# A change to a kernel

A Trainium2 kernel in Tile. Each change is traced through the code before it is run; then its result is given, and at the end why.

## The inputs

From the reference program:

~~~python
D_MODEL = 2048
BATCH = 1
SEQ = 1024
DEPTH = 2
POOL_WIDTH = D_MODEL // 2
POOL_WINDOWS = (2, 4, 8, 16)
POOL_GROUP = POOL_WIDTH // len(POOL_WINDOWS)
DIFF_WIDTH = D_MODEL // 2
DIFF_HEAD_DIM = 64
DIFF_HEADS = DIFF_WIDTH // (2 * DIFF_HEAD_DIM)
AB_WIDTH = POOL_WIDTH + DIFF_WIDTH
AB_IN = POOL_WIDTH + 3 * DIFF_WIDTH + AB_WIDTH
FOURIER_WIDTH = D_MODEL
FOURIER_GROUPS = 4
FOURIER_GROUP = FOURIER_WIDTH // FOURIER_GROUPS
C_IN = 2 * FOURIER_WIDTH
Q_BLOCK = 128
NORM_EPS = 1e-6
N_AB_LAYERS = (DEPTH + 1) // 2
N_C_LAYERS = DEPTH // 2
kernel_name = "hybrid_pool_diffattn_fourier_encoder"
_first_inputs = setup_inputs
~~~

The reference program's inputs, by name, type and shape:

~~~text
x: float32 [1, 1024, 2048]
c: float32 [1, 2048]
norm_w: float32 [2, 2048]
ada_w: float32 [2, 2048, 6144]
ada_b: float32 [2, 6144]
w_in_ab: float32 [1, 2048, 6144]
w_pool: float32 [1, 4, 256, 256]
pool_scale: float32 [1, 1024]
q_norm_w: float32 [1, 64]
k_norm_w: float32 [1, 64]
lambda_q1: float32 [1, 64]
lambda_k1: float32 [1, 64]
lambda_q2: float32 [1, 64]
lambda_k2: float32 [1, 64]
subln_w: float32 [1, 128]
w_out_ab: float32 [1, 2048, 2048]
w_in_c: float32 [1, 2048, 4096]
w_fourier: float32 [1, 4, 512, 512]
w_out_c: float32 [1, 2048, 2048]
~~~

## The kernel

This version passes the check below. Parts that the changes do not touch are left out, as marked.

~~~python
from contextlib import ExitStack
import numpy as np
import concourse.bass as bass
import concourse.tile as tile
from concourse import mybir
from concourse.masks import make_identity
from concourse._compat import with_exitstack
F32 = mybir.dt.float32
F32R = mybir.dt.float32r
I32 = mybir.dt.int32
AF = mybir.ActivationFunctionType
ALU = mybir.AluOpType
PSUM = bass.MemoryType.PSUM
DRAM = bass.MemoryType.DRAM
D = 2048
S = 1024
KT = 16
ADA_BUFS, T_BUFS = 3, 5
YA = 7
AHEAD = {2: 6, 5: 8, 7: 10, 9: 12, 12: 14}
BESIDE = 14
HEADS = 8
EPS = 1e-6
WINDOWS = (2, 4, 8, 16)
LAMBDA_INIT = 0.8 - 0.6
NP = 516
SEG = 258
AB_HALF = (36, 37, 38)
AB_START = (32, 33, 34, 35)
AB_ORDER = (35, 0, 1, 39, 2, 3, 4, 5, 6, 7) + tuple(
    t for j in range(8) for t in (8 + j, 16 + j, 24 + j)) + tuple(range(40, 48))
C_C, C_NW, C_AB, C_PS, C_QW, C_KW, C_SUB, C_LAM = 0, 16, 48, 144, 152, 153, 154, 155
N_COLS = 159
@with_exitstack
def encoder_trunk_kernel(ctx, tc, xT, cols, ada_ss, ada_rest, ab_half, ab_mid, ab_tail, ab_start, ab_rest, w_pool, ab_out,
                         c_start, c_gate, c_u, w4ab, w4mid, o_start, c_out,
                         t_edge, t_dist, t_cosc, t_sinc, t_alt, t_cosp, t_sinp, t_altp, out,
                         stop=99, dbg=None):
    nc = tc.nc
    P = 128
    def finish(**t):
        for n in t:
            if dbg and n in dbg:
                nc.sync.dma_start(dbg[n], t[n])
    dr = ctx.enter_context(tc.tile_pool(name="dr", bufs=1, space=DRAM))
    def scratch(name, shape):
        return dr.tile(shape, F32, name=name, tag=name)
    ya_d = scratch("ya_d", [8, P, S])
    ga_d = scratch("ga_d", [8, P, S])
    q_d = scratch("q_d", [HEADS, 4, P, 4, 256])
    k_d = scratch("k_d", [HEADS, P, 2, S])
    v_d = scratch("v_d", [HEADS, P, 2, S])
    gb_d = scratch("gb_d", [HEADS, P, S])
    xp_d = scratch("xp_d", [KT, P, S])
    yb_d = scratch("yb_d", [HEADS, P, S])
    x1_d = scratch("x1_d", [KT, P, S])
    sg_d = scratch("sg_d", [KT, P, S])
    heo_d = scratch("heo_d", [KT, P, S])
    m1_d = scratch("m1_d", [4, 2, P, 2, 2, 512])
    m1x_d = scratch("m1x_d", [4, P, 2, 512])
    yc_d = scratch("yc_d", [KT, P, S])
    yae_d = scratch("yae_d", [KT, P, NP])
    cst = ctx.enter_context(tc.tile_pool(name="cst", bufs=1))
    def const(name, shape, dt=F32):
        return cst.tile(shape, dt, name=name, tag=name)
    col = const("col", [P, N_COLS])
    nc.sync.dma_start(col, cols)
    edge = const("edge", [P, 4, 16])
    nc.sync.dma_start(edge, t_edge)
    ident = const("ident", [P, P])
    make_identity(nc, ident)
    ones = const("ones", [P, P])
    nc.vector.memset(ones, 1.0)
    ones_r = const("ones_r", [P, P], F32R)
    nc.vector.tensor_copy(ones_r, ones)
    blk_r = const("blk_r", [P, P], F32R)
    nc.vector.tensor_scalar(out=blk_r, in0=ones, scalar1=0.0, scalar2=None, op0=ALU.mult)
    for r in (slice(0, 64), slice(64, 128)):
        nc.vector.tensor_copy(blk_r[r, r], ones[r, r])
    eps_c = const("eps_c", [P, 1])
    nc.vector.memset(eps_c, EPS)
    shift = [const(f"shift{i}", [P, KT]) for i in range(2)]
    scale = [const(f"scale{i}", [P, KT]) for i in range(2)]
    gate = [const(f"gate{i}", [P, KT]) for i in range(2)]
    nc.scalar.preload_act_table_set("natural_log_exp_and_others")
    cact = const("cact", [P, KT])
    nc.scalar.activation(cact, col[:, C_C:C_C + 16], AF.Exp, scale=-1.0)
    nc.vector.tensor_scalar(out=cact, in0=cact, scalar1=1.0, scalar2=None, op0=ALU.add)
    nc.vector.reciprocal(out=cact, in_=cact)
    nc.vector.tensor_tensor(out=cact, in0=cact, in1=col[:, C_C:C_C + 16], op=ALU.mult)
    qw = const("qw", [P, HEADS])
    for h in range(HEADS):
        nc.vector.tensor_scalar(out=qw[:, h:h + 1], in0=col[:, C_QW:C_QW + 1],
                                scalar1=2.0 ** (h + 1 - 3), scalar2=None, op0=ALU.mult)
    subw = const("subw", [P, 1])
    nc.vector.tensor_scalar(out=subw, in0=col[:, C_SUB:C_SUB + 1], scalar1=1.0 - LAMBDA_INIT,
                            scalar2=None, op0=ALU.mult)
    neglam = const("neglam", [P, 1])
    wp = ctx.enter_context(tc.tile_pool(name="wp", bufs=3))
    py = ctx.enter_context(tc.tile_pool(name="py", bufs=16))
    def split(src, hi, lo, eng):
        nc.scalar.copy(hi, src)
        eng.tensor_tensor(out=lo, in0=src, in1=hi.bitcast(F32), op=ALU.subtract)
    def split_w(src, eng):
        n = src.shape[-1]
        wh = wp.tile([P, NP], F32R, name="wh", tag="wh")
        wl = wp.tile([P, NP], F32R, name="wl", tag="wl")
        split(src, wh[:, :n], wl[:, :n], eng)
        return wh, wl
    def load_w(src, eng=None):
        raw = wp.tile([P, 2, src.shape[-1]], F32, name="raw", tag="raw")
        nc.sync.dma_start(raw, src)
        for u in range(2):
            yield split_w(raw[:, u], eng or nc.gpsimd)
    H0, H1 = slice(0, 512), slice(512, 1024)
    PASSES = ((0, 0), (1, 0), (0, 1))
    def mm_k(ps, w, a, first, last, halves=(H0, H1), passes=PASSES):
        for i, j in passes:
            for hs in halves:
                nc.tensor.matmul(ps[:, hs], lhsT=w[i], rhs=a[j][:, hs],
                                 start=(first and i + j == 0), stop=(last and j == 1))
    def side_by_side(ps, w, a, first, last, halves, order=range(4)):
        for passes in (PASSES[:2], PASSES[2:]):
            for m in order[:len(ps)]:
                mm_k(ps[m], cols_of(w, m), a, first, last, halves[m], passes)
    def cols_of(w, j):
        return [p[:, 128 * j:128 * j + 128] for p in w]
    def stream(src, order=range(KT // 2)):
        for kc in order:
            for u, w in enumerate(load_w(src[kc])):
                yield 2 * kc + u, w
    def start_tiles(ps, weights, act, halves=((H0, H1),) * 4, ahead={}, first=True, count=KT):
        for n, (k, w) in enumerate(weights):
            a = act(k)
            side_by_side(ps, w, a, first and n == 0, n == count - 1, halves)
            if k in ahead:
                act(ahead[k])
    def m_tile(ps, chunks, act, halves=(H0, H1), first=True, last=True):
        k, k_n = 0, sum(src.shape[-1] // 64 for src in chunks)
        for src in chunks:
            for w in load_w(src):
                for j in range(src.shape[-1] // 128):
                    mm_k(ps, cols_of(w, j), act[k], first and k == 0, last and k == k_n - 1, halves)
                    k += 1
    class Halves:
        def __init__(self, *t):
            self.t = t
        def __getitem__(self, key):
            return self.t[key[1] is H1]
    def rsqrt_piece(r0, w, sums, count, hs):
        nc.scalar.activation(r0[:, hs], sums[:, hs], AF.Ln, bias=eps_c, scale=1.0 / count)
        nc.scalar.activation(r0[:, hs], r0[:, hs], AF.Exp, scale=-0.5)
        nc.scalar.activation(w[:, hs], r0[:, hs], AF.Square)
        nc.vector.scalar_tensor_tensor(out=w[:, hs], in0=sums[:, hs], scalar=count * EPS, in1=w[:, hs],
                                       op0=ALU.add, op1=ALU.mult)
        nc.vector.tensor_scalar(out=w[:, hs], in0=w[:, hs], scalar1=-0.5 / count, scalar2=1.5,
                                op0=ALU.mult, op1=ALU.add)
        nc.vector.tensor_tensor(out=r0[:, hs], in0=r0[:, hs], in1=w[:, hs], op=ALU.mult)
    def rsqrt_mean(pool, sums, count, tag="t"):
        r0 = pool.tile([P, S], F32, name="r0", tag=tag)
        w = pool.tile([P, S], F32, name="w", tag=tag)
        for hs in (H0, H1) if isinstance(sums, Halves) else (slice(0, S),):
            rsqrt_piece(r0, w, sums, count, hs)
        return r0
    def ada_chunk(acc, w, kc):
        for u in range(2):
            k, a = 2 * kc + u, acc[u % len(acc)]
            if k < len(acc):
                nc.vector.tensor_scalar(out=a, in0=w[:, u], scalar1=cact[:, k:k + 1], scalar2=None,
                                        op0=ALU.mult)
            else:
                nc.vector.scalar_tensor_tensor(out=a, in0=w[:, u], scalar=cact[:, k:k + 1],
                                               in1=a, op0=ALU.mult, op1=ALU.add)
    def column(pst, acc):
        for b in range(4):
            nc.tensor.matmul(pst[:, b:b + 1], lhsT=acc[:, 128 * b:128 * b + 128], rhs=ones[:, 0:1],
                             start=True, stop=True)
    def set_shift(i, k, n, pst):
        o = C_AB + 48 * i + k
        nc.vector.tensor_tensor(out=shift[i][:, k:k + n], in0=pst, in1=col[:, o:o + n], op=ALU.add)
    def set_scale(i, k, n, pst):
        o = C_AB + 48 * i + 16 + k
        s = scale[i][:, k:k + n]
        nc.vector.tensor_tensor(out=s, in0=pst, in1=col[:, o:o + n], op=ALU.add)
        nc.vector.scalar_tensor_tensor(out=s, in0=s, scalar=1.0,
                                       in1=col[:, C_NW + 16 * i + k:C_NW + 16 * i + k + n],
                                       op0=ALU.add, op1=ALU.mult)
    def set_gate(i, k, n, pst):
        o = C_AB + 48 * i + 32 + k
        nc.vector.tensor_tensor(out=gate[i][:, k:k + n], in0=pst, in1=col[:, o:o + n], op=ALU.add)
    px = ExitStack()
    pz = px.enter_context(tc.tile_pool(name="pz", bufs=16, reuse_waits="tile"))
    st, psx = ExitStack(), ExitStack()
    psp = psx.enter_context(tc.tile_pool(name="ps0", bufs=3, space=PSUM))
    sp = st.enter_context(tc.tile_pool(name="start", bufs=T_BUFS))
    nw_b = col[:, C_AB + 16:C_AB + 32]
    nc.vector.scalar_tensor_tensor(out=nw_b, in0=nw_b, scalar=1.0,
                                   in1=col[:, C_NW:C_NW + 16], op0=ALU.add, op1=ALU.mult)
    hs_r = [None] * KT
    ps = Halves(*[psp.tile([P, 512], F32, name="ps", tag="ps") for _ in range(2)])
    xs = []
    for k in range(KT):
        x = pz.tile([P, S], F32, name="x", tag="z")
        nc.sync.dma_start(x, xT[k])
        xs.append(x)
        sq = sp.tile([P, S], F32, name="sq", tag="t")
        nc.scalar.activation(sq, x, AF.Square)
        for hs in (H0, H1):
            nc.tensor.matmul(ps[:, hs], lhsT=ones, rhs=sq[:, hs], start=(k == 0), stop=(k == KT - 1))
    def ada_of(G):
        acc = [sp.tile([P, 512], F32, name=f"acc{i}", tag=f"acc{i}", bufs=2) for i in range(2)]
        for kc in range(8):
            w = sp.tile([P, 2, 512], F32, name="w", tag="ada", bufs=ADA_BUFS)
            nc.sync.dma_start(w, ada_ss[G, kc])
            ada_chunk(acc, w, kc)
        return acc[0], nc.vector.tensor_tensor(out=acc[0], in0=acc[0], in1=acc[1], op=ALU.add)
    ada0 = ada_of(0)
    with tc.issue_after(ada0[1].ins):
        rstd = rsqrt_mean(sp, ps, D)
    lam2 = const("lam2", [P, 2])
    for i in range(2):
        nc.vector.tensor_tensor(out=lam2[:, i:i + 1], in0=col[:, C_LAM + 2 * i:C_LAM + 2 * i + 1],
                                in1=col[:, C_LAM + 2 * i + 1:C_LAM + 2 * i + 2], op=ALU.mult)
    ps = psp.tile([P, 512], F32, name="col", tag="col", bufs=1)
    nc.tensor.matmul(ps[:, 0:2], lhsT=ones, rhs=lam2, start=True, stop=True)
    nc.scalar.activation(lam2, ps[:, 0:2], AF.Exp)
    nc.vector.tensor_tensor(out=neglam, in0=lam2[:, 1:2], in1=lam2[:, 0:1], op=ALU.subtract)
    nc.vector.tensor_scalar(out=neglam, in0=neglam, scalar1=-LAMBDA_INIT, scalar2=None, op0=ALU.add)
    def h_piece(k, x, hf, hh, hl, i, eng, mul, hs):
        mul.tensor_tensor(out=hf[:, hs], in0=x[:, hs], in1=rstd[:, hs], op=ALU.mult)
        for dst in (hh, hf):
            nc.scalar.activation(dst[:, hs], hf[:, hs], AF.Identity, scale=scale[i][:, k:k + 1],
                                 bias=shift[i][:, k:k + 1])
        eng.tensor_tensor(out=hl[:, hs], in0=hf[:, hs], in1=hh.bitcast(F32)[:, hs], op=ALU.subtract)
    def make_h(k, x, hf, i, pool, tag, eng, mul):
        hh = pool.tile([P, S], F32R, name="hh", tag=tag)
        hl = pool.tile([P, S], F32R, name="hl", tag=tag)
        h_piece(k, x, hf, hh, hl, i, eng, mul, slice(0, S))
        hs_r[k] = (hh, hl)
    def h_of(k):
        if hs_r[k] is None:
            G = k // 2
            acc, _ = ada0 if G == 0 else ada_of(G)
            pst = psp.tile([P, 512], F32, name="col", tag="col", bufs=1)
            column(pst, acc)
            for kk in (2 * G, 2 * G + 1):
                nc.scalar.activation(scale[0][:, kk:kk + 1], pst[:, 2 + kk % 2:3 + kk % 2], AF.Identity,
                                     scale=col[:, C_NW + kk:C_NW + kk + 1], bias=nw_b[:, kk:kk + 1])
                nc.scalar.activation(shift[0][:, kk:kk + 1], pst[:, kk % 2:1 + kk % 2], AF.Identity,
                                     bias=col[:, C_AB + kk:C_AB + kk + 1])
                hf = sp.tile([P, S], F32, name="hf", tag="t")
                make_h(kk, xs[kk], hf, 0, *((py, "y") if kk < 8 else (pz, "z")), nc.gpsimd,
                       nc.gpsimd if kk % 2 else nc.vector)
        return hs_r[k]
    def silu_out(dst, src, n=S):
        y = sp.tile([P, S], F32, name="sg", tag="t")
        nc.scalar.activation(y[:, :n], src, AF.Silu)
        nc.sync.dma_start(dst, y[:, :n])
    acc_ps = [psp.tile([P, S], F32, name="ps", tag="ps") for _ in AB_HALF]
    start_tiles(acc_ps, stream(ab_half, range(3)), h_of, ahead={0: 2, 2: 4}, count=6)
    parts = []
    for ps in acc_ps:
        parts.append(sp.tile([P, S], F32, name="part", tag="part", bufs=3))
        nc.scalar.copy(parts[-1], ps)
    acc_ps = [psp.tile([P, S], F32, name="ps", tag="ps") for _ in range(3)]
    acc_ps.append(psp.tile([P, 512], F32, name="psh", tag="psh", bufs=1))
    start_tiles(acc_ps, stream(ab_start), h_of, ((H0, H1),) * 3 + ((H0,),), AHEAD)
    for t, ps in zip(AB_START[:3], acc_ps):
        silu_out(ga_d[t - 32], ps)
    silu_out(ga_d[AB_START[3] - 32, :, H0], acc_ps[3], 512)
    for i, t in enumerate(AB_HALF):
        ps = psp.tile([P, S], F32, name="ps", tag="ps")
        m_tile(ps, [ab_mid[i], ab_tail[i]], hs_r[6:])
        nc.vector.tensor_tensor(out=parts[i], in0=ps, in1=parts[i], op=ALU.add)
        silu_out(ga_d[t - 32], parts[i])
    st.close()
    psx.close()
    pw = ExitStack()
    wk = pw.enter_context(tc.tile_pool(name="wk1", bufs=4, side="right", reuse_waits="tile"))
    def ada_work():
        for G in range(16):
            acc = wk.tile([P, 512], F32, name="acc", tag="acc", bufs=1)
            for kc in range(8):
                w = wk.tile([P, 2, 512], F32, name="adaw", tag="ada", bufs=2)
                nc.sync.dma_start(w, ada_rest[G, kc])
                ada_chunk([acc], w, kc)
                if kc % 3 == 2:
                    yield
            pst = psp.tile([P, S], F32, name="aux", tag="aux")
            column(pst, acc)
            part, k = G // 4, 4 * (G % 4)
            ((lambda *a: set_gate(0, *a)), (lambda *a: set_shift(1, *a)),
             (lambda *a: set_scale(1, *a)), (lambda *a: set_gate(1, *a)))[part](k, 4, pst[:, 0:4])
            yield
    pooled = {}
    def open_u(ps):
        u = wk.tile([P, 1040], F32, name="u", tag="t")
        nc.vector.memset(u[:, 0:8], 0.0)
        nc.vector.memset(u[:, 1032:1040], 0.0)
        nc.scalar.copy(u[:, 8:1032], ps)
        return u
    def evac_u(t, u):
        g, w = t // 2, WINDOWS[t // 2]
        s2 = wk.tile([P, 1040], F32, name="s2", tag="s2", bufs=1)
        nc.gpsimd.tensor_tensor(out=s2[:, 1:1039], in0=u[:, 0:1038], in1=u[:, 1:1039], op=ALU.add)
        win = s2
        if w >= 4:
            s4 = wk.tile([P, 1040], F32, name="s4", tag="t")
            nc.vector.tensor_tensor(out=s4[:, 2:1038], in0=s2[:, 1:1037], in1=s2[:, 3:1039], op=ALU.add)
            win = s4
        if w >= 8:
            nc.gpsimd.tensor_tensor(out=s2[:, 4:1036], in0=s4[:, 2:1034], in1=s4[:, 6:1038], op=ALU.add)
            win = s2
        if w >= 16:
            nc.vector.tensor_tensor(out=s4[:, 8:1032], in0=s2[:, 4:1028], in1=s2[:, 12:1036], op=ALU.add)
            win = s4
        p = wk.tile([P, S], F32, name="p", tag="t")
        nc.vector.scalar_tensor_tensor(out=p, in0=win[:, 8:1032], scalar=1.0 / w, in1=u[:, 8:1032],
                                       op0=ALU.mult, op1=ALU.subtract)
        for a, e in ((0, 0), (1016, 8)):
            nc.vector.tensor_tensor(out=p[:, a:a + 8], in0=win[:, 8 + a:16 + a],
                                    in1=edge[:, g, e:e + 8], op=ALU.mult)
            nc.vector.tensor_tensor(out=p[:, a:a + 8], in0=p[:, a:a + 8], in1=u[:, 8 + a:16 + a],
                                    op=ALU.subtract)
        ph = wk.tile([P, S], F32R, name="ph", tag="sh", bufs=2)
        pl = wk.tile([P, S], F32R, name="pl", tag="sl", bufs=2)
        split(p, ph, pl, nc.gpsimd)
        pooled[t] = (ph, pl)
        if t % 2 == 0:
            return None
        def product():
            raw = wk.tile([P, 512], F32, name="rp", tag="ada", bufs=2)
            nc.sync.dma_start(raw, w_pool[g])
            w = [wk.tile([P, 512], F32R, name=f"wpl{i}", tag=f"wpl{i}", bufs=1) for i in range(2)]
            split(raw, *w, nc.gpsimd)
            for d in range(2):
                y = wk.tile([P, S], F32, name="ga", tag="t")
                nc.sync.dma_start(y, ga_d[2 * g + d])
                po = psp.tile([P, S], F32, name="aux", tag="aux")
                for k in range(2):
                    mm_k(po, cols_of(w, 2 * k + d), pooled[t - 1 + k], k == 0, k == 1)
                c = C_PS + 2 * g + d
                nc.vector.scalar_tensor_tensor(out=y, in0=po, scalar=col[:, c:c + 1], in1=y,
                                               op0=ALU.mult, op1=ALU.mult)
                nc.sync.dma_start(ya_d[2 * g + d], y)
        return product
    def evac_qk(ps, w_col, store):
        sq = wk.tile([P, S], F32, name="sq", tag="t")
        nc.scalar.activation(sq, ps, AF.Square)
        sh = wk.tile([P, S], F32R, name="sh", tag="sh", bufs=2)
        sl = wk.tile([P, S], F32R, name="sl", tag="sl", bufs=2)
        split(sq, sh, sl, nc.vector)
        pn = psp.tile([P, S], F32, name="aux", tag="aux")
        for n, part in enumerate((sh, sl)):
            for hs in (H0, H1):
                nc.tensor.matmul(pn[:, hs], lhsT=blk_r, rhs=part[:, hs], start=(n == 0), stop=(n == 1))
        r = rsqrt_mean(wk, pn, 64)
        nc.vector.scalar_tensor_tensor(out=r, in0=ps, scalar=w_col, in1=r, op0=ALU.mult, op1=ALU.mult)
        sh = wk.tile([P, S], F32R, name="sh", tag="sh", bufs=2)
        sl = wk.tile([P, S], F32R, name="sl", tag="sl", bufs=2)
        split(r, sh, sl, nc.gpsimd)
        store(sh.bitcast(F32), sl.bitcast(F32))
    def store_q(h):
        def f(hi, lo):
            for j in range(2):
                for n, part in enumerate((hi, lo)):
                    for r in range(2):
                        nc.sync.dma_start(
                            q_d[h, :, 64 * r:64 * r + 64, 2 * j + n].rearrange("a p c -> p a c"),
                            part[64 * j:64 * j + 64].rearrange("p (a c) -> p a c", a=4))
        return f
    def store_k(h):
        def f(hi, lo):
            for j in range(2):
                for n, part in enumerate((hi, lo)):
                    nc.sync.dma_start(k_d[h, 64 * n:64 * n + 64, j], part[64 * j:64 * j + 64])
        return f
    def evac_v(h, ps):
        v = wk.tile([P, S], F32, name="v", tag="t")
        nc.scalar.copy(v, ps)
        pv = psp.tile([P, S], F32, name="aux", tag="aux")
        for t in range(8):
            nc.tensor.transpose(pv[:, 128 * t:128 * t + 128], v[:, 128 * t:128 * t + 128], ident)
        sh = wk.tile([P, S], F32R, name="sh", tag="sh", bufs=2)
        sl = wk.tile([P, S], F32R, name="sl", tag="sl", bufs=2)
        split(pv, sh, sl, nc.vector)
        nc.sync.dma_start(v_d[h, :, 0], sh.bitcast(F32))
        nc.sync.dma_start(v_d[h, :, 1], sl.bitcast(F32))
    last_silu = []
    def evac(t, ps):
        if t < 8:
            return evac_u(t, open_u(ps))
        if t < 16:
            evac_qk(ps, qw[:, t - 8:t - 7], store_q(t - 8))
        elif t < 24:
            evac_qk(ps, col[:, C_KW:C_KW + 1], store_k(t - 16))
        elif t < 32:
            evac_v(t - 24, ps)
        else:
            y = wk.tile([P, S], F32, name="sg", tag="t")
            last_silu[:] = [nc.scalar.activation(y, ps, AF.Silu).ins]
            nc.sync.dma_start(ga_d[t - 32] if t < 40 else gb_d[t - 40], y)
    psx = ExitStack()
    psp = psx.enter_context(tc.tile_pool(name="ps1", bufs=2, space=PSUM, reuse_waits="tile"))
    p2 = ExitStack()
    def head_load(h):
        kk = []
        for j in range(2):
            kk.append(pa.tile([P, S], F32R, name="k", tag="k", bufs=3))
            nc.gpsimd.dma_start(kk[j], k_d[h, :, j])
        return kk
    def q_load(h, pr):
        q = pa.tile([P, 4, 256], F32R, name="q", tag="q")
        nc.gpsimd.dma_start(q, q_d[h, pr])
        return q
    units = []
    def new_unit(u):
        h, t = divmod(u, 8)
        unit = dict(h=h, t=t, s=[], sm=pa.tile([P, 8], F32, name="sm", tag="sm", bufs=6))
        unit["k"] = head_load(h) if t == 0 else units[-1]["k"]
        unit["q"] = q_load(h, t // 2) if t % 2 == 0 else units[-1]["q"]
        units.append(unit)
    ada_it, later = ada_work(), None
    for n, t in enumerate(AB_ORDER):
        if t == 40:
            for _ in ada_it:
                pass
            pw.close()
            pa = p2.enter_context(tc.tile_pool(name="att1", bufs=2, side="right", reuse_waits="tile"))
            wk = pw.enter_context(tc.tile_pool(name="wk1b", bufs=3, side="right", reuse_waits="tile"))
        ps = psp.tile([P, S], F32, name="ps", tag="ps" if n else "aux")
        if n == 0:
            m_tile(ps, [ab_rest[n, 0], ab_rest[n, 1]], hs_r, (H1,))
            y = wk.tile([P, S], F32, name="sg", tag="t")
            nc.scalar.activation(y[:, 0:512], ps[:, H1], AF.Silu)
            nc.sync.dma_start(ga_d[t - 32, :, H1], y[:, 0:512])
        else:
            m_tile(ps, [ab_rest[n, 0], ab_rest[n, 1]], hs_r)
# ... lines 439 to 441 left out
        if t == 43:
            dist = pa.tile([P, 1920], F32, name="dist", tag="dist", bufs=1)
# ... lines 444 to 456 left out
    pb = px.enter_context(tc.tile_pool(name="att2", bufs=2, reuse_waits="tile"))
    pd = px.enter_context(tc.tile_pool(name="att0", bufs=2, side="right", reuse_waits="tile"))
    psx = ExitStack()
    psa = psx.enter_context(tc.tile_pool(name="ps2", bufs=1, space=PSUM, reuse_waits="tile"))
    def load_y(keep, ktag, pool, src, tag, eng=None):
        t = pool.tile([P, S], F32, name="yt", tag=tag)
        nc.sync.dma_start(t, src)
        yh = keep.tile([P, S], F32R, name="yh", tag=ktag)
        yl = keep.tile([P, S], F32R, name="yl", tag=ktag)
        split(t, yh, yl, eng or nc.gpsimd)
        return yh, yl
    def out_a():
        for m in range(BESIDE):
            w2 = list(load_w(ab_out[m, 0]))
            x = pd.tile([P, S], F32, name="xo", tag="xo", bufs=1)
            nc.sync.dma_start(x, xT[m])
            for hs in (H0, H1):
                po = psa.tile([P, 512], F32, name="po", tag="po", bufs=1)
# ... lines 475 to 485 left out
    def scores(unit, j):
        off = 896 - 128 * unit["t"]
        tq, sm = unit["t"] % 2, unit["sm"]
        pq = psa.tile([P, S], F32, name="pq", tag="pq", bufs=2)
# ... lines 490 to 493 left out
        e = pb.tile([P, S], F32, name=f"s{j}", tag=f"s{j}", bufs=3 - j)
# ... lines 495 to 506 left out
    def turn(unit, b):
        tq, a = unit["t"] % 2, unit["s"][0]
        qs = slice(128 * tq, 128 * tq + 128)
        pt = psa.tile([P, 4, P], F32, name="pt", tag="pt", bufs=2)
        for i in range(4):
            kt = 4 * b + i
            nc.tensor.transpose(pt[:, i], a[:, 128 * kt:128 * kt + 128], ident)
        split(pt, unit["th"][:, 4 * b:4 * b + 4, qs], unit["tl"][:, 4 * b:4 * b + 4, qs], nc.vector)
    def values(unit, b):
        if b == 0:
            unit["po"] = psa.tile([P, 256], F32, name="pav", tag="pav", bufs=1)
# ... lines 518 to 527 left out
    def head_norm(h, oc):
        sq = pd.tile([P, S], F32, name="sqo", tag="g", bufs=1)
        nc.scalar.activation(sq, oc, AF.Square, scale=2.0 ** -32)
        th = pb.tile([P, S], F32R, name="sqh", tag="nh", bufs=1)
        tl = pb.tile([P, S], F32R, name="sql", tag="nl", bufs=1)
        split(sq, th, tl, nc.gpsimd)
        yield
        pst = psa.tile([P, 512], F32, name="pst", tag="pav", bufs=1)
# ... lines 536 to 540 left out
        z = pa.tile([P, 6, 8], F32, name="z8", tag="z8", bufs=1)
        zi = pa.tile([P, 8], I32, name="zi", tag="zi", bufs=1)
# ... lines 543 to 558 left out
        zh = pa.tile([P, 8], F32R, name="zh", tag="zh", bufs=1)
        nc.vector.tensor_copy(zh, z[:, 4])
        nc.vector.tensor_tensor(out=z[:, 5], in0=z[:, 4], in1=zh.bitcast(F32), op=ALU.subtract)
        dh = pb.tile([P, 8, P], F32R, name="dh", tag="nh", bufs=1)
        dl = pb.tile([P, 8, P], F32R, name="dl", tag="nl", bufs=1)
        for dst, r in ((dh, zh.bitcast(F32)), (dl, z[:, 5])):
            nc.gpsimd.tensor_tensor(out=dst,
                                    in0=ident.rearrange("p (o n) -> p o n", o=1).broadcast_to([P, 8, P]),
                                    in1=r.rearrange("p (t o) -> p t o", o=1).broadcast_to([P, 8, P]),
                                    op=ALU.mult)
        yield
        g = pd.tile([P, S], F32, name="g", tag="g", bufs=1)
        nc.sync.dma_start(g, gb_d[h])
        nc.gpsimd.tensor_tensor(out=g, in0=oc, in1=g, op=ALU.mult)
        for b, hs in enumerate((H0, H1)):
            pr = psa.tile([P, 512], F32, name="pr", tag="pav", bufs=1)
# ... lines 575 to 577 left out
            if b == 0:
                yield
        nc.gpsimd.tensor_tensor(out=oc, in0=oc, in1=g, op=ALU.mult)
        nc.sync.dma_start(yb_d[h], oc)
        yield
    N = 8 * HEADS
    def open_unit(unit, last):
        h, t = unit["h"], unit["t"]
        if t == 0:
            unit["v"] = [pb.tile([P, S], F32R, name="v", tag="v", bufs=3) for _ in range(2)]
            for n in range(2):
                nc.gpsimd.dma_start(unit["v"][n], v_d[h, :, n])
            unit["oc"] = pa.tile([P, S], F32, name="oc", tag="t")
        else:
            unit["v"], unit["oc"] = last["v"], last["oc"]
        if t % 2 == 0:
            unit["th"] = pb.tile([P, 8, 256], F32R, name="th", tag="th")
            unit["tl"] = pb.tile([P, 8, 256], F32R, name="tl", tag="tl")
        else:
            unit["th"], unit["tl"] = last["th"], last["tl"]
    ya = [load_y(py, "y", pa, ya_d[k], "t", nc.gpsimd if k % 2 else nc.vector) for k in range(YA)]
    with tc.issue_after(last_silu[0]):
        ya += [load_y(py, "y", pa, ya_d[k], "t", nc.gpsimd if k % 2 else nc.vector) for k in range(YA, 8)]
    beside, spent, norm = out_a(), 0, []
    START, EACH, TAIL = 12, 9, (24, 30, 0)
    PASS, EVAC = 16, 150
    pace = dict(now=0, due=0, shut=0, done=0)
    def fill(n):
        pace["due"] = min(pace["due"] + n, 48 * BESIDE - pace["done"])
        while pace["due"] and pace["now"] >= pace["shut"]:
            next(beside, None)
            pace["due"] -= 1
            pace["done"] += 1
            pace["now"] += PASS
            if pace["done"] % 24 == 0:
                pace["shut"] = pace["now"] + EVAC
    def other(f, cost, *args):
        f(*args)
        pace["now"] += cost
# ... lines 617 to 651 left out
    pz = px.enter_context(tc.tile_pool(name="pz2", bufs=16, reuse_waits="tile"))
    pw = ExitStack()
    wk = pw.enter_context(tc.tile_pool(name="wk3", bufs=4, side="right", reuse_waits="tile"))
    psx = ExitStack()
    psp = psx.enter_context(tc.tile_pool(name="ps3", bufs=3, space=PSUM, reuse_waits="tile"))
    yb = [load_y(pz, "z", wk, yb_d[k], "t") for k in range(8)]
    pss = Halves(*[psp.tile([P, 512], F32, name="pss", tag="aux", bufs=2) for _ in range(2)])
    full = {m: psp.tile([P, S], F32, name="ps", tag="ps") for m in range(BESIDE, KT)}
    for m in full:
        m_tile(full[m], [ab_out[m, 0]], ya, last=False)
    def squares(t, hs):
        nc.vector.scalar_tensor_tensor(out=t.x[:, hs], in0=t.ps[:, hs], scalar=gate[0][:, t.m:t.m + 1],
                                       in1=t.x[:, hs], op0=ALU.mult, op1=ALU.add)
        nc.scalar.activation(t.sq[:, hs], t.x[:, hs], AF.Square)
        split(t.sq[:, hs], t.sh[:, hs], t.sl[:, hs], nc.vector)
    def sums(t, halves, first=False, last=False):
        for n, part in enumerate((t.sh, t.sl)):
            for hs in halves:
                nc.tensor.matmul(pss[:, hs], lhsT=ones_r, rhs=part[:, hs],
                                 start=(first and n == 0), stop=(last and n == 1))
    def products(t, w2, halves, ks=range(8)):
        for k in ks:
            mm_k(t.ps, cols_of(w2[k // 4], k % 4), yb[k], k == 0 and t.m < BESIDE, k == 7, halves)
    class Tile1:
        def __init__(self, m, pool, tag):
            self.m = m
            self.x = wk.tile([P, S], F32, name="x1", tag="t")
            nc.sync.dma_start(self.x, xp_d[m] if m < BESIDE else xT[m])
            self.sq = pool.tile([P, S], F32, name="sq", tag=tag)
            self.sh = wk.tile([P, S], F32R, name="sh", tag="sh", bufs=2)
            self.sl = wk.tile([P, S], F32R, name="sl", tag="sl", bufs=2)
    order = list(range(BESIDE, KT)) + list(range(BESIDE))
    for m in order[:-2]:
        t = Tile1(m, wk, "t")
        t.ps = full[m] if m in full else psp.tile([P, S], F32, name="ps", tag="ps")
# ... lines 687 to 690 left out
    tc.keep_in_program_order(nc.scalar.preload_act_table_set("natural_log_exp_and_others"))
    ta, tb = [Tile1(m, py, "y") for m in order[-2:]]
    ta.ps = psp.tile([P, S], F32, name="ps", tag="ps")
    tb.ps = Halves(*[psp.tile([P, 512], F32, name="ps", tag="ps") for _ in range(2)])
    weights = lambda t: list(load_w(ab_out[t.m, 1]))
    rstd = wk.tile([P, S], F32, name="r0", tag="t")
    r_w = py.tile([P, S], F32, name="w", tag="y")
    x_h = [py.tile([P, S], F32, name="xh", tag="y") for _ in range(6)]
    for k in range(3):
        nc.sync.dma_start(x_h[k], x1_d[k])
    hs_r = [None] * KT
    products(ta, weights(ta), (H0,))
    squares(ta, H0)
# ... lines 704 to 713 left out
    for k in range(3):
        hs_r[k] = [py.tile([P, S], F32R, name=n, tag="y") for n in ("hh", "hl")]
        h_piece(k, x_h[k], x_h[3 + k], *hs_r[k], 1, nc.gpsimd, nc.vector, H0)
    w2 = weights(tb)
    products(tb, w2, (H1,), range(6))
# ... lines 719 to 722 left out
    acc_ps = [psp.tile([P, S], F32, name="ps", tag="ps") for _ in range(3)]
    acc_ps.append(Halves(*[psp.tile([P, 512], F32, name="ps3", tag="aux", bufs=2) for _ in range(2)]))
    weights = stream(c_start)
    w_h = [next(weights)[1] for _ in range(3)]
    def gate_products(k, hs):
        side_by_side(acc_ps, w_h[k], hs_r[k], k == 0, False, ((hs,),) * 4, (0, 1, 3, 2))
# ... lines 729 to 736 left out
    def table(src, name):
        raw = wp.tile([P, 2, 256], F32, name="raw", tag="raw")
        nc.sync.dma_start(raw, src)
        hi = wk.tile([P, 2, 256], F32R, name=name + "h", tag=name + "h", bufs=1)
        lo = wk.tile([P, 2, 256], F32R, name=name + "l", tag=name + "l", bufs=1)
        split(raw, hi, lo, nc.vector)
        return hi, lo
    def channel_dft(g):
        mid = wk.tile([P, 512], F32, name="mid", tag="mid", bufs=1)
        nc.sync.dma_start(mid, w4mid[g:g + 1, :].broadcast_to([P, 512]))
        ra = wp.tile([P, 2, 512], F32, name="ra", tag="raw")
        nc.sync.dma_start(ra, w4ab[g, 0])
        rb = wp.tile([P, 2, 512], F32, name="rb", tag="raw")
        nc.sync.dma_start(rb, w4ab[g, 1])
        for par in range(2):
            f = wk.tile([P, 2, 512], F32, name="f", tag="t")
            nc.vector.tensor_tensor(out=f, in0=ra, in1=rb, op=ALU.add if par == 0 else ALU.subtract)
            w2 = [wk.tile([P, 2, 512], F32R, name=n, tag=n, bufs=2) for n in ("sh", "sl")]
# ... lines 755 to 759 left out
            for c, (tab, cs) in enumerate(tabs):
                if c == 2:
                    pm = []
                pm.append(psp.tile([P, 512], F32, name="pm", tag="aux", bufs=2))
# ... lines 764 to 770 left out
                m = wk.tile([P, 2, 512], F32, name="m", tag="t")[:, 0:nb]
# ... lines 772 to 779 left out
                sh = wk.tile([P, 2, 512], F32R, name="sh", tag="sh", bufs=2)[:, 0:nb]
                sl = wk.tile([P, 2, 512], F32R, name="sl", tag="sl", bufs=2)[:, 0:nb]
# ... lines 782 to 785 left out
    def load_table(par, tb, s, pool, tag):
        w = NP if par == 0 else 512
        raw = pool.tile([P, NP], F32, name="traw", tag=tag)
        nc.sync.dma_start(raw[:, :w], (t_cosp if par == 0 else t_sinp)[s])
        split(raw[:, :w], tb[0][:, s, :w], tb[1][:, s, :w], nc.gpsimd)
    mid_h = const("mid_h", [P, KT])
    def even_odd(k, hf):
        eo = wk.tile([P, S], F32, name="eo", tag="sl", bufs=2)
        nc.gpsimd.tensor_tensor(out=eo[:, 1:512], in0=hf[:, 1:512], in1=hf[:, 1023:512:-1], op=ALU.add)
        nc.gpsimd.tensor_tensor(out=eo[:, 513:1024], in0=hf[:, 1:512], in1=hf[:, 1023:512:-1],
                                op=ALU.subtract)
        nc.vector.tensor_copy(eo[:, 0:1024:512], hf[:, 0:1].broadcast_to([P, 2]))
        nc.vector.tensor_copy(mid_h[:, k:k + 1], hf[:, 512:513])
        nc.sync.dma_start(heo_d[k], eo)
    def h1_of(k):
        if hs_r[k] is None:
            x = wk.tile([P, S], F32, name="x1", tag="t")
            nc.sync.dma_start(x, x1_d[k])
            hf = wk.tile([P, S], F32, name="hf", tag="sh", bufs=2)
            make_h(k, x, hf, 1, *((py, "y") if k < 8 else (pz, "z")), nc.vector, nc.vector)
            even_odd(k, hf)
        return hs_r[k]
    def evac_g(m, ps):
        y = wk.tile([P, S], F32, name="sg", tag="t")
        for hs in (H0, H1) if isinstance(ps, Halves) else (slice(0, S),):
            nc.scalar.activation(y[:, hs], ps[:, hs], AF.Silu)
        nc.sync.dma_start(sg_d[m], y)
    for k in range(3):
        even_odd(k, x_h[3 + k])
    start_tiles(acc_ps, weights, h1_of, first=False, count=KT - 3)
    for m, ps in enumerate(acc_ps):
        evac_g(m, ps)
# ... lines 818 to 820 left out
    alt = wk.tile([P, 8], F32, name="alt", tag="alt", bufs=1)
    nc.sync.dma_start(alt, t_alt)
    p5x, pr = ExitStack(), ExitStack()
    for m in range(4, KT):
        if m in (6, 8, 10, 12):
            channel_dft(m // 2 - 3)
        if m == 13:
            pw.close()
            pt = p5x.enter_context(tc.tile_pool(name="p5t", bufs=1, side="right", reuse_waits="tile"))
            pn = pr.enter_context(tc.tile_pool(name="p5n", bufs=1, side="right", reuse_waits="tile"))
            wk = pw.enter_context(tc.tile_pool(name="wk3b", bufs=4, side="right", reuse_waits="tile"))
            tb = [pt.tile([P, 4, NP], F32R, name=f"tb{n}", tag=f"tb{n}") for n in range(2)]
            for i in range(4):
                load_table(0, tb, i, wk, "t")
            altp_f = wk.tile([P, NP], F32, name="altp_f", tag="t")
            nc.sync.dma_start(altp_f, t_altp)
            altp = pn.tile([P, NP], F32R, name="altp", tag="altp")
            nc.vector.tensor_copy(altp, altp_f)
            x256 = [pn.tile([P, 4, P], F32R, name=f"x256{n}", tag=f"x256{n}") for n in range(2)]
            x512 = [pn.tile([P, P], F32R, name=f"x512{n}", tag=f"x512{n}") for n in range(2)]
# ... lines 841 to 845 left out
        ps = psp.tile([P, S], F32, name="ps", tag="ps")
# ... lines 847 to 856 left out
    p5 = px.enter_context(tc.tile_pool(name="p5", bufs=2, reuse_waits="tile"))
    pc = pr.enter_context(tc.tile_pool(name="p5c", bufs=1, side="right", reuse_waits="tile"))
    psx, psr = ExitStack(), ExitStack()
    psu = psx.enter_context(tc.tile_pool(name="ps5", bufs=1, space=PSUM, reuse_waits="tile"))
    psp = psr.enter_context(tc.tile_pool(name="ps5c", bufs=2, space=PSUM, reuse_waits="tile"))
    def load_hx(par, i):
        raw = wp.tile([P, 2, 512], F32, name="hraw", tag="raw")
        nc.sync.dma_start(raw, heo_d[2 * i:2 * i + 2, :, 512 * par:512 * par + 512].rearrange("k p s -> p k s"))
        hh = py.tile([P, 2, 512], F32R, name="hh", tag="y")
        hl = py.tile([P, 2, 512], F32R, name="hl", tag="y")
        split(raw, hh, hl, nc.vector)
        return hh, hl
    def channels(par, hx, g, us, ends):
        nw = SEG if par == 0 else 256
        pu = [psu.tile([P, 512], F32, name=f"pu{s}", tag=f"pu{s}") for s in range(4)]
        if par == 0:
            acc = pc.tile([P, SEG], F32, name="acc5", tag="acc5")
        for i in range(8):
            raw = wp.tile([P, 2, 2, SEG], F32, name="uraw", tag="raw")
            nc.sync.dma_start(raw, c_u[g, i])
            f = p5.tile([P, 2, SEG], F32, name="uf", tag="uf", bufs=3)
            nc.vector.tensor_tensor(out=f[:, :, :nw], in0=raw[:, :, 0, :nw], in1=raw[:, :, 1, :nw],
                                    op=ALU.add if par == 0 else ALU.subtract)
            fh = wp.tile([P, 2, SEG], F32R, name="ufh", tag="wh")
            fl = wp.tile([P, 2, SEG], F32R, name="ufl", tag="wl")
            split(f[:, :, :nw], fh[:, :, :nw], fl[:, :, :nw], nc.gpsimd)
            hh, hl = hx[i]
            for s, u in ([(s, u) for s in range(4) for u in range(2)] if i == 7 else
# ... lines 885 to 887 left out
                for n, (w, a) in enumerate(((hh, fh), (hh, fl), (hl, fh))):
                    nc.tensor.matmul(pu[s][:, :nw], lhsT=w[:, u, ss], rhs=a[:, u, :nw],
                                     start=(k == 0 and n == 0), stop=(k == KT - 1 and n == 2))
            for u in range(2):
                k = 2 * i + u
# ... lines 893 to 899 left out
        uh = p5.tile([P, 4, SEG], F32R, name="uh", tag="uh", bufs=4)
        ul = p5.tile([P, 4, SEG], F32R, name="ul", tag="ul", bufs=4)
# ... lines 902 to 904 left out
        if par == 0:
            eh = pc.tile([P, SEG], F32R, name="eh", tag="eh", bufs=4)
            el = pc.tile([P, SEG], F32R, name="el", tag="el", bufs=4)
# ... lines 908 to 912 left out
    def spread(dst, src):
        return dst.rearrange("p (b n) -> p b n", b=2), src[:, :, 0:SEG]
    def positions(par, tb, stat, end, pool, name, bufs):
        if par == 0:
            pp = psp.tile([P, 2, 512], F32, name="pp", tag="pp")
            segs = ((pp[:, 0, 0:258], slice(0, 258)), (pp[:, 1, 0:258], slice(258, 516)))
        else:
            pp = psp.tile([P, 512], F32, name="pp", tag="pp")
# ... lines 921 to 926 left out
        ah = pool.tile([P, NP], F32R, name="ah", tag=name + "h", bufs=bufs)
        al = pool.tile([P, NP], F32R, name="al", tag=name + "l", bufs=bufs)
# ... lines 929 to 937 left out
    def mixed(par, tb, g, us, ends, more):
        parts = []
        for c in range(2):
            m1 = p5.tile([P, 2, 512], F32R, name="m1", tag="m1", bufs=3)
            nc.gpsimd.dma_start(m1, m1_d[g, par, :, :, c])
            cs = slice(128 * c, 128 * c + 128)
            a = positions(par, tb, lambda w, s: us[g][w][:, s, cs],
# ... lines 945 to 947 left out
        if par == 0:
            if g == 0:
                more.append(positions(par, tb, lambda w, s: x256[w][:, s], x512, pc, "a2", 1))
            m1x = pc.tile([P, 2, 512], F32R, name="m1x", tag="m1x")
            nc.gpsimd.dma_start(m1x, m1x_d[g])
            parts.append((lambda w, ds: m1x[:, w, ds], more[0]))
        for d in range(4):
            kd = 4 * g + d
            ds = slice(128 * d, 128 * d + 128)
            if par == 0:
                pp = psp.tile([P, 2, 512], F32, name="pp", tag="pp")
                segs = ((pp[:, 0, 0:258], slice(0, 258)), (pp[:, 1, 0:258], slice(258, 516)))
            else:
                pp = psp.tile([P, 512], F32, name="pp", tag="pp")
# ... lines 962 to 967 left out
            if par == 0:
                yt = p5.tile([P, NP], F32, name="yt", tag="t2", bufs=4)
                nc.scalar.copy(*spread(yt, pp))
                nc.sync.dma_start(yae_d[kd], yt)
            else:
                ye = more.tile([P, NP], F32, name="ye", tag="ye", bufs=3)
                nc.sync.dma_start(ye, yae_d[kd])
                y = more.tile([P, S], F32, name="sg", tag="sg", bufs=3)
                nc.sync.dma_start(y, sg_d[kd])
                dn = p5.tile([P, 512], F32, name="dn", tag="t2", bufs=4)
                if g == 3:
                    po, pp = pp, p5.tile([P, 512], F32, name="yo", tag="t2", bufs=4)
# ... lines 980 to 982 left out
                nc.vector.tensor_tensor(out=y[:, 0:512], in0=y[:, 0:512], in1=dn, op=ALU.mult)
                nc.gpsimd.tensor_tensor(out=y[:, 1023:511:-1], in0=y[:, 1023:511:-1], in1=ye[:, 1:513],
                                        op=ALU.mult)
                if g == 3:
                    yh = py.tile([P, S], F32R, name="yh", tag="y")
                    yl = py.tile([P, S], F32R, name="yl", tag="y")
                    split(y, yh, yl, nc.gpsimd)
                    y1[kd] = (yh, yl)
                else:
                    nc.sync.dma_start(yc_d[kd], y)
            yield
    def run(gen, n=-1):
        while n and next(gen, gen) is not gen:
            n -= 1
    y1 = [None] * KT
    us, ends, a256, hx = [], [], [], []
    for i in range(8):
# ... lines 1000 to 1010 left out
    pc = pr.enter_context(tc.tile_pool(name="p5s", bufs=1, side="right", reuse_waits="tile"))
    psp = psr.enter_context(tc.tile_pool(name="ps5s", bufs=4, space=PSUM, reuse_waits="tile"))
    us = []
    tb = [pt.tile([P, 4, NP], F32R, name=f"tb{n}", tag=f"tb{n}") for n in range(2)]
# ... lines 1015 to 1029 left out
    for kd in range(2):
        y1[kd] = load_y(py, "y", pc, yc_d[kd], f"yr{kd}", nc.vector)
    run(o)
    px.close()
# ... lines 1034 to 1040 left out
    py6 = px.enter_context(tc.tile_pool(name="py6", bufs=16, reuse_waits="tile"))
    p6 = px.enter_context(tc.tile_pool(name="p6", bufs=4, reuse_waits="tile"))
    psx = ExitStack()
    psp = psx.enter_context(tc.tile_pool(name="ps6", bufs=4, space=PSUM, reuse_waits="tile"))
    def y_of(k):
        if y1[k] is None:
            y1[k] = load_y(*((py, "y") if k < 4 else (py6, "y")), p6, yc_d[k], "ty", nc.vector)
        return y1[k]
    def evac_o(m, ps):
        x = p6.tile([P, S], F32, name="x", tag="t")
        nc.sync.dma_start(x, x1_d[m])
        nc.vector.scalar_tensor_tensor(out=x, in0=ps, scalar=gate[1][:, m:m + 1], in1=x,
                                       op0=ALU.mult, op1=ALU.add)
        nc.sync.dma_start(out[m], x)
    acc_ps = [psp.tile([P, S], F32, name="ps", tag="ps") for _ in range(4)]
    start_tiles(acc_ps, stream(o_start, (0, 1, 6, 7, 2, 3, 4, 5)), y_of)
    for m, ps in enumerate(acc_ps):
        evac_o(m, ps)
    for m in range(4, KT):
        ps = psp.tile([P, S], F32, name="ps", tag="ps")
# ... lines 1061 to 1064 left out
def _tiles(w, order):
    w = w.reshape(2, 8, 128, -1, 128)[:, :, :, list(order)]
    return np.ascontiguousarray(w.transpose(3, 0, 2, 1, 4)).reshape(len(order), 2, 128, 2, 512)
def _start(w, order):
    w = w.reshape(-1, 2, 128, w.shape[1] // 128, 128)[:, :, :, list(order)]
    w = w.reshape(-1, 2, 128, 128 * len(order))
    return np.ascontiguousarray(w.transpose(0, 2, 1, 3))
def _columns(v):
    return np.asarray(v).reshape(-1, 128).T
# ... lines 1074 to 1097 left out
    live = (k <= 512)
# ... lines 1099 to 1104 left out
def layouts(x, c, norm_w, ada_w, ada_b, w_in_ab, w_pool, pool_scale, q_norm_w, k_norm_w,
            lambda_q1, lambda_k1, lambda_q2, lambda_k2, subln_w, w_out_ab, w_in_c, w_fourier, w_out_c):
    a = {}
    a["xT"] = np.ascontiguousarray(np.asarray(x)[0].T).reshape(KT, 128, S)
    pad = lambda v: np.concatenate([np.asarray(v)[0], np.zeros(64, np.float32)])[:, None]
    a["cols"] = np.ascontiguousarray(np.concatenate(
# ... lines 1111 to 1149 left out
NAMES = ("xT", "cols", "ada_ss", "ada_rest", "ab_half", "ab_mid", "ab_tail", "ab_start", "ab_rest", "w_pool", "ab_out", "c_start", "c_gate",
         "c_u", "w4ab", "w4mid", "o_start", "c_out", "t_edge", "t_dist", "t_cosc", "t_sinc", "t_alt", "t_cosp",
         "t_sinp", "t_altp")
def kernel(**inputs):
    import concourse.bacc as _bacc
    from concourse.bass_utils import run_bass_kernel_spmd as _run
    arrays = layouts(**inputs)
    nc = _bacc.Bacc("TRN2", target_bir_lowering=False, num_devices=1)
    args = [nc.dram_tensor(n + "_in", arrays[n].shape, F32, kind="ExternalInput").ap() for n in NAMES]
    out = nc.dram_tensor("outT", (KT, 128, S), F32, kind="ExternalOutput").ap()
    with tile.TileContext(nc) as tc:
        encoder_trunk_kernel(tc, *args, out)
    r = _run(nc, [{n + "_in": arrays[n] for n in NAMES}], core_ids=[0])
    return np.ascontiguousarray(r.results[0]["outT"].reshape(D, S).T).reshape(1, S, D)
~~~

## The check

Each version is built for the chip and then run in the instruction-level simulator with its race detector on. The run must end, and the outputs must be finite and agree with the reference within bounds. A version can fail by a data race, a semaphore race, a deadlock, NaN or inf, wrong values, a read of memory that it has not written, or a refusal by the build. The simulator fills memory that was never written with NaN and refuses most reads of bytes that still belong to an earlier tile. Tile gives a tile its slot at its first write; tiles of one tag take their slots in the order in which the code first writes them, while other ready work may be reordered; a deadlock over slots is found when the kernel is built.

## Change 1, to the kernel above

~~~diff
--- before.py
+++ after.py
@@ -15,7 +15,7 @@
 D = 2048
 S = 1024
 KT = 16
-ADA_BUFS, T_BUFS = 3, 5
+ADA_BUFS, T_BUFS = 5, 3
 YA = 7
 AHEAD = {2: 6, 5: 8, 7: 10, 9: 12, 12: 14}
 BESIDE = 14
@@ -248,8 +248,7 @@
                                      scale=col[:, C_NW + kk:C_NW + kk + 1], bias=nw_b[:, kk:kk + 1])
                 nc.scalar.activation(shift[0][:, kk:kk + 1], pst[:, kk % 2:1 + kk % 2], AF.Identity,
                                      bias=col[:, C_AB + kk:C_AB + kk + 1])
-                hf = sp.tile([P, S], F32, name="hf", tag="t")
-                make_h(kk, xs[kk], hf, 0, *((py, "y") if kk < 8 else (pz, "z")), nc.gpsimd,
+                make_h(kk, xs[kk], xs[kk], 0, *((py, "y") if kk < 8 else (pz, "z")), nc.gpsimd,
                        nc.gpsimd if kk % 2 else nc.vector)
         return hs_r[k]
     def silu_out(dst, src, n=S):
~~~

### Trace

1. The diff, in order.
 - `ADA_BUFS, T_BUFS = 5, 3`: in pool `sp`, tag "ada" goes from 3 to 5 slots and tag "t" from 5 to 3.
 - In `h_of`, the line `hf = sp.tile([P, S], F32, name="hf", tag="t")` goes, and `make_h` receives `xs[kk]` for both `x` and `hf`. This touches the sixteen `xs` tiles of pool `pz`, tag "z".

2. Space in `sp`. A "t" tile `[P, S]` F32 is 4096 bytes per partition, and an "ada" tile `[P, 2, 512]` F32 is also 4096. Two slots gained and two lost cancel, so the total is unchanged.

3. Can three "t" slots starve? The users are `sq` (one at a time), `r0` and `w` in `rsqrt_mean`, and `sg` in `silu_out`. `r0` becomes `rstd` and is read by every `h_piece`, so it holds one slot until k = 15. `w` is released after the rsqrt, and each `sq` after its two matmuls. Two slots remain for `sg`, each released by its store. No step needs three at once beside `rstd`, so this closes.

4. Five "ada" slots: `ada_of` writes each `w` by DMA and `ada_chunk` reads it twice. More slots only permit more prefetch.

5. In-place arithmetic of `h_piece` with x = hf = `xs[kk]`. The multiply writes `hf` from `x` and `rstd` elementwise at equal addresses. `for dst in (hh, hf)` writes `hh` from `hf`, then `hf` from itself. The subtraction `hl = hf - hh` follows. The original row is not needed afterwards: `sq` read it earlier, and the tracked write-after-read edge orders that Square before the multiply. Operands are F32 SBUF on GpSimd, VectorE and ScalarE, as earlier `hf` was. The values are therefore the same.

6. What changes in lifetime? Formerly the last reader of `xs[kk]` was the multiply. Now it is `eng.tensor_tensor(out=hl[:, hs], in0=hf[:, hs], ...)`, the same instruction that first writes `hl`. Does any `hl` need the slot of its own `xs[kk]`?

7. Early trips. For kk < 8, `hh` and `hl` come from `py`, tag "y", 16 slots: eight pairs, exactly 16. Pool `pz` is untouched by these, and each of `xs[0]` to `xs[7]` is released after its own subtraction. After kk = 7, eight z slots are free and `xs[8..15]` hold the other eight.

8. Later trips, with `(pz, "z")` and 16 slots. The pairs are kept in `hs_r` and read later by `m_tile(ps, [ab_mid[i], ab_tail[i]], hs_r[6:])` and by the `ab_rest` products over all of `hs_r`, so none is released within this phase.
 - kk = 8: 8 live x, then `hh`, `hl`: 10 held; `xs[8]` goes, leaving 9.
 - kk = 12: before it, 4 pairs (8) and `xs[12..15]` (4) make 12; plus two is 14; after release 13.
 - kk = 14: before it, 6 pairs (12) and `xs[14]`, `xs[15]` make 14; `hh` and `hl` fill slots 15 and 16; the subtraction runs, and `xs[14]` goes, leaving 15.
 - kk = 15: 7 pairs (14) and `xs[15]` make 15. `hh` takes the sixteenth. `hl` is a seventeenth tile.

9. Follow `hl` of kk = 15. In order of first write it is allocation 32 of tag "z", numbered from 1, and the only tile that can leave is `xs[15]`. That tile leaves after all its accessors, of which the last is this very subtraction. The instruction needs a slot that only its own completion frees. In the passing code the multiply into the separate `hf` freed `xs[15]` before `hl` was written, so 16 slots sufficed.

10. Could another release rescue it? The stored pairs 8 to 14 are needed by `ab_tail` products placed after `start_tiles(acc_ps, stream(ab_start), h_of, ...)`, and the `ab_start` stream itself needs k = 15. Those later readers come after in the code, and the `ab_rest` products need even the whole of `hs_r`, including 15. Tag "y" is a separate set of slots. Trip kk = 15 is surely reached: `AHEAD` has `12: 14`, and `h_of(14)` builds both 14 and 15 with G = 7. No schedule avoids it.

11. Weighing: space, values and the "t" and "ada" counts close. One certain fault remains, a slot cycle on tag "z" at kk = 15, visible while slots are assigned during the build, before any execution. The forecast is a deadlock.

Verdict before the run: it deadlocks (chance of passing: 4 in 100).

### Result

The version deadlocked.

~~~text
DeadlockException: Deadlock detected!
Tile hl_1187 (needed by I-1191, InstTensorTensor from kernel.py::234) is waiting for a slot of tag 'z' of pool 'pz' (bufs=16); all of that tag's slots are held by hh_1043, hh_1051, hh_1178, hh_1186, hh_827, hh_835, hh_935, hh_943, hl_1044, hl_1052, hl_1179, hl_828, hl_836, hl_936, hl_944, x_226.
Tile wh_1306 (needed by I-1308, InstTensorCopy from kernel.py::102) is waiting for a slot of tag 'wh' (without tag= or offset=, a tile's tag is its name) of pool 'wp' (bufs=3); all of that tag's slots are held by wh_1244, wh_1284, wh_1294.
Tile raw_1452 (needed by I-1453, InstDMACopy from kernel.py::112) is waiting for a slot of tag 'raw' (without tag= or offset=, a tile's tag is its name) of pool 'wp' (bufs=3); all of that tag's slots are held by raw_1304, raw_1367, raw_1389.
Tile ps_1281 (needed by I-1288, InstMatmult from kernel.py::120) is waiting for a slot of tag 'ps' (without tag= or offset=, a tile's tag is its name) of pool 'ps0' (bufs=3); all of that tag's slots are held by ps_569, ps_570, ps_571.
If the tiles on a line above must be live at the same time, raise bufs= for their tag or give some of them another tag.
  line 1159, in kernel: with tile.TileContext(nc) as tc:
~~~

## Trying a fix

Step 9 found it: hl_1187 is the `hl` of kk = 15; the 16 holders are x_226, which is `xs[15]`, plus eight `hh` and seven `hl`. The wh, raw and ps lines follow from that stop. Only this last trip needs a separate `hf`.

~~~diff
--- before.py
+++ after.py
@@ -249,5 +249,6 @@
                 nc.scalar.activation(shift[0][:, kk:kk + 1], pst[:, kk % 2:1 + kk % 2], AF.Identity,
                                      bias=col[:, C_AB + kk:C_AB + kk + 1])
-                make_h(kk, xs[kk], xs[kk], 0, *((py, "y") if kk < 8 else (pz, "z")), nc.gpsimd,
+                hf = xs[kk] if kk < KT - 1 else sp.tile([P, S], F32, name="hf", tag="t")
+                make_h(kk, xs[kk], hf, 0, *((py, "y") if kk < 8 else (pz, "z")), nc.gpsimd,
                        nc.gpsimd if kk % 2 else nc.vector)
         return hs_r[k]
~~~

At kk = 15 the multiply becomes the last reader of `xs[15]`, so its slot frees before `hl` is written; kk = 14 peaks at exactly 16. The one `hf` takes a "t" slot beside `rstd`, out of three, and is released before the `sg` tiles need more. Space in `sp` stays as it was. Fifteen trips remain in place with tracked orderings. A fault hidden behind the first is the small remaining risk. Chance of passing: 93 in 100.

The patched version passed the check.

The run confirms the forecast: one separate `hf` breaks the "z" cycle, three "t" slots suffice, and no second fault lay behind it; the patched version was not run on a chip. The patch cures the fault for the check. It gives up in-place work at kk = 15 only. The patched version passed, so no other printed place needs mending; `h1_of` and the `x_h` rows already pass a separate `hf`.

## Why change 1 failed

An instruction cannot wait for a slot that its own completion frees. Tile gives a slot at a tile's first write and takes it back after the last accessor, so an input consumed by the instruction that first writes a tile of the same tag closes a cycle when the tag is full and no other tile of it can leave first. Before the change, a separate `hf` in tag "t" let the earlier multiply end the input's life.

On a chip. The build stops while the instructions are being ordered, so no program exists and nothing reaches a chip.

The trace in hindsight. The forecast was right, and by the real cause. Steps 6, 8 and 9 decided it, and they hold: the moved last reader, the count 14 + 1 + 1 = 16 at kk = 15, and the release that only the waiting instruction could give. The patched version keeps "t" at 3 slots and "ada" at 5, which bears out steps 3 and 4 even with one `hf` more in "t". It runs the fifteen trips below kk = 15 in place, which bears out step 5 for them. Step 10 rests on printed lines.

To carry over. When a separate temporary is replaced by in-place use of an input tile, find the input's new last reader and check whether that instruction, or one that it waits for, makes the first write of a tile in the same tag; then count the slots where the tag is fullest, which here is the last trip, and ask which other tile could leave first.
